# A change to a kernel

A Trainium2 kernel in raw Bass. Each change is traced through the code before it is run; then its result is given, and at the end why.

## The inputs

From the reference program:

~~~python
D_MODEL = 1024
BATCH = 1
SEQ = 1024
DEPTH = 1
DEC_BATCH = 1
DEC_SEQ = 64
PAST_LEN = 256
CHUNK = 64
Q_BLOCK = 128
RET_HEADS = 4
RET_DK = 128
RET_DV = 256
MLA_HEADS = 8
Q_LORA = 512
KV_LORA = 256
NOPE_DIM = 128
ROPE_DIM = 64
V_DIM = 128
D_FF = ((8 * D_MODEL // 3 + 255) // 256) * 256
ROPE_BASE = 10000.0
EPS = 1e-6
RET_QK_W = RET_HEADS * RET_DK
RET_V_W = RET_HEADS * RET_DV
MLA_Q_W = MLA_HEADS * (NOPE_DIM + ROPE_DIM)
MLA_KV_W = MLA_HEADS * (NOPE_DIM + V_DIM)
MLA_V_W = MLA_HEADS * V_DIM
IN_W = 2 * RET_QK_W + 2 * RET_V_W + Q_LORA + KV_LORA + ROPE_DIM + 2 * D_MODEL
kernel_name = "retnet_mla_parallel_gated_stream_step"
_drawn_inputs = setup_inputs
def setup_inputs(seed: int = 0) -> dict:
    key = jax.random.key(seed)
    ks = jax.random.split(key, 24)
    f32 = jnp.float32
    def w(k, shape, fan_in):
        return jax.random.normal(k, shape, f32) * fan_in ** -0.5
    def gain(k, shape):
        return 1.0 + 0.02 * jax.random.normal(k, shape, f32)
    return {
        "x_prompt": jax.random.normal(ks[0], (BATCH, SEQ, D_MODEL), f32),
        "x_sample": jax.random.normal(ks[1], (DEC_BATCH, DEC_SEQ, D_MODEL), f32),
        "cache_ckv": jax.random.normal(ks[2], (DEPTH, DEC_BATCH, PAST_LEN, KV_LORA), f32),
        "cache_kpe": jax.random.normal(ks[3], (DEPTH, DEC_BATCH, PAST_LEN, ROPE_DIM), f32),
        "state_ret": 0.5 * jax.random.normal(ks[4], (DEPTH, DEC_BATCH, RET_HEADS, RET_DK, RET_DV), f32),
        "norm_mix_w": gain(ks[5], (DEPTH, D_MODEL)),
        "w_in": w(ks[6], (DEPTH, D_MODEL, IN_W), D_MODEL),
        "q_norm_w": gain(ks[7], (DEPTH, Q_LORA)),
        "w_uq": w(ks[8], (DEPTH, Q_LORA, MLA_Q_W), Q_LORA),
        "kv_norm_w": gain(ks[9], (DEPTH, KV_LORA)),
        "w_ukv": w(ks[10], (DEPTH, KV_LORA, MLA_KV_W), KV_LORA),
        "ret_gn_w": gain(ks[11], (DEPTH, RET_V_W)),
        "w_ret_o": w(ks[12], (DEPTH, RET_V_W, D_MODEL), RET_V_W),
        "w_mla_o": w(ks[13], (DEPTH, MLA_V_W, D_MODEL), MLA_V_W),
        "w_out": w(ks[14], (DEPTH, D_MODEL, D_MODEL), D_MODEL),
        "norm_ffn_w": gain(ks[15], (DEPTH, D_MODEL)),
        "w_gate_up": w(ks[16], (DEPTH, D_MODEL, 2 * D_FF), D_MODEL),
        "w_down": w(ks[17], (DEPTH, D_FF, D_MODEL), D_FF),
        "norm_final_w": gain(ks[18], (D_MODEL,)),
    }
def setup_inputs(seed=0):
    import zlib
    import numpy as np
    out = dict(_drawn_inputs(seed))
    spreads = {}
    factors = {'q_norm_w': 8.0,
     'kv_norm_w': 2.734,
     'ret_gn_w': 8.0,
     'norm_ffn_w': 4.03,
     'norm_final_w': 8.358,
     'cache_ckv': 2.794,
     'cache_kpe': 3.891}
    for name, (base, spread) in spreads.items():
        noise = np.random.default_rng([zlib.crc32(name.encode()), seed]).standard_normal(out[name].shape)
        drawn = base * np.exp(spread * noise) if base else spread * noise
        out[name] = __import__('jax').numpy.asarray(drawn.astype(out[name].dtype))
    for name, factor in factors.items():
        out[name] = (out[name] * factor).astype(out[name].dtype)
    return out
~~~

## The kernel

This version passes the check below. Parts that the changes do not touch are left out, as marked.

~~~python
from contextlib import ExitStack
import concourse.bass as bass
from concourse import mybir
F32 = mybir.dt.float32
F32R = mybir.dt.float32r
ALU = mybir.AluOpType
ACT = mybir.ActivationFunctionType
AX = mybir.AxisListType
P = 128
D_MODEL = 1024
SEQ = 1024
DEC = 64
# ... lines 13 to 15 left out
RH, DK, DV = 4, 128, 256
# ... lines 17 to 27 left out
HALF = TOK // 2
# ... lines 29 to 33 left out
X_OPENS, Y_OPENS, Z_OPENS = 0, 1, 3
FIRST_ORDER = (0, 3, 2, 1, 4, 5, 6)
OCTETS, STEPS, UNITS = 6, 7, 28
GATE_RET, GATE_A, GATE_B, BRANCH_RET, BRANCH_MLA, MIX_OUT = range(OCTETS)
# ... lines 38 to 43 left out
C21, C11, C22, C12 = range(4)
# ... lines 45 to 127 left out
def build(nc, a, o):
    with ExitStack() as ctx:
# ... lines 130 to 132 left out
        def sem(name):
            return ctx.enter_context(nc.semaphore(name))
# ... lines 135 to 138 left out
        TMP = 24576
# ... lines 140 to 150 left out
        half = at("half", CON + 1600, [1])
# ... lines 152 to 229 left out
        sq = [at(f"sq{i}", TMP + 4 * HALF * i, [HALF]) for i in range(4)]
# ... lines 231 to 352 left out
        so_low = sem("so_low")
# ... lines 354 to 365 left out
        m_sum = sem("m_sum")
        sm_out, SY_OUT, SM_OUT = x_in[0:STEPS], 48 + 64, 48 + 128
# ... lines 368 to 374 stand in the diff
        tw_sum = sem("tw_sum")
        tw_high = sem("tw_high")
        tw_low = sem("tw_low")
        q_done = sem("q_done")
        x_part = sem("x_part")
# ... lines 380 to 388 left out
        y_out, Y_OUT = sm_out, [SM_OUT if s in (4, 6) else SY_OUT for s in range(STEPS)]
        s_sum_p = sem("s_sum_p")
        s_high = sem("s_high")
        s_low = sem("s_low")
# ... lines 393 to 468 left out
        def y_sum_at(e, name):
            return 4 * e + ("S3", "S1", "S2", "S4").index(name) + 1
# ... lines 471 to 476 left out
        def d_blocks(g, part_of):
            return slice(2 * part_of, min(2 * part_of + 2, DOWN_GROUPS[g]))
        def down_target(s):
            return (C11, C12, C22, C21, C11, C22, C12)[s]
        LAST_STEP = 2 * UNITS - 4
# ... lines 482 to 488 stand in the diff
            return (0, HALF) if c in (C11, C12) else (HALF, TOK)
        def tile_of(c, p):
            return p if c in (C21, C11) else p + 4
        def acc(c, p):
            c0, c1 = tail_of(c)
            return hg[:, tile_of(c, p), c0:c1]
# ... lines 495 to 500 left out
        def bm(c, p):
            return bm_pair(c, p // 2 * 2)[:, p % 2, :]
        def turn_of(o):
            return 0 if o == GATE_RET else 1
        def final_at(o, c, p):
            return 8 * turn_of(o) + (4 if c in (C11, C12) else 0) + p + 1
        def t_sum_at(o, name, p):
            return 16 * o + {"T3": 2 * p, "T2": 2 * p + 1, "T4": 8 + p, "T1": 12 + p}[name] + 1
        PIECE_OCTETS = (GATE_RET, BRANCH_RET, BRANCH_MLA, MIX_OUT)
# ... lines 510 to 515 left out
        def piece_number(o, i):
            return 16 * PIECE_OCTETS.index(o) + i + (EARLY if o in (BRANCH_MLA, MIX_OUT) else 0)
        def early_number(k):
            return 16 * PIECE_OCTETS.index(BRANCH_MLA) + k
# ... lines 520 to 525 left out
        def operand_turn(o, n):
            s, p = divmod(n, 4)
            if o == MIX_OUT and n in (7, 8):
                return STEPS * o + 3, n - 7
            if o == MIX_OUT and s == 2 or p not in (1, 2) or (o, s) == (MIX_OUT, STEPS - 1):
                return None
            return STEPS * o + s + 1, p - 1
        def operand_raw(j, part_of):
            p = 2 * part_of
            if loaded(j):
                return s_raw[j % 3][:, p:p + 2, :]
            s = j % STEPS
            c = (C11, C22, C11, C22, None, C21)[s]
# ... lines 539 to 550 stand in the diff
        def piece_quadrant(o, i):
            return ((C11, C12, C22, C21) if o == MIX_OUT else (C21, C11, C22, C12))[i // 4], i % 4
# ... lines 553 to 566 left out
        def acc_tiles(c, tiles):
            c0, c1 = tail_of(c)
            first = tile_of(c, 0)
            return hg[:, first + tiles.start:first + tiles.stop, c0:c1]
        def quadrant(c):
            c0, c1 = tail_of(c)
            return hg[:, tile_of(c, 0):tile_of(c, 0) + 4, c0:c1]
# ... lines 574 to 580 left out
        def ret_ahead(h):
# ... lines 582 to 584 left out
            ahead = {("Q", 1): n + 2, ("K", 0): n + 3, ("V", 0): n + 4}
            if h == 1:
                ahead["Q", 0] = n + 1
            if h < RH - 1:
                ahead["V", 1] = n + 5
# ... lines 590 to 603 left out
        def _(sp):
# ... lines 605 to 684 left out
            def operand_load(j):
                o, s = divmod(j, STEPS)
                source = (s_x, s_x, s_x, s_yg, s_ym, s_m)[o]
                if j > 2:
                    sp.wait_ge(oct_done, 4 * (j - 2))
                if source is s_m:
                    sp.wait_ge(sm_out[s], SM_OUT)
                elif source is s_yg:
                    sp.wait_ge(sm_out[s], SY_OUT)
                sp.dma_start(s_raw[j % 3][:, :, :], source[s]).then_inc(s_in[j % 3], 16)
            def piece_free(m):
                if m >= PIECES:
# ... lines 697 to 707 left out
                    else:
# ... lines 709 to 711 left out
                        elif u < 8:
                            sp.wait_ge(final_p, final_at(BRANCH_MLA, C11, u - 4))
                        elif u < 16:
                            sp.wait_ge(final_v, final_at(BRANCH_MLA, (C22, C12)[u // 4 - 2], u % 4))
                        else:
                            sp.wait_ge(o_copy, 12 * MIX_OUT + u - 15)
            def early_load(k):
                m = early_number(k)
                c, p = (C11, C12, C22)[k // 4], k % 4
# ... lines 721 to 723 left out
            def piece_load(o, i):
# ... lines 725 to 728 left out
                source = {GATE_RET: yr_spill[tile], BRANCH_RET: gate_spill[0, tile], BRANCH_MLA: gate_spill[1, tile],
                          MIX_OUT: a["x"][:, tile, :]}[o]
                piece_free(m)
                sp.dma_start(pieces[m % PIECES][:, :], source[:, c0:c1]).then_inc(piece_in[m % PIECES], 16)
            def first_loads(c):
                if c == 2:
                    sp.wait_ge(w_low, I_OCT)
                    for half in range(2):
                        row_load(0, 0, half)
                elif c == 5:
                    sp.wait_ge(prep_out, 16 * STEPS * 8)
                    sp.wait_ge(z_done, 9 * (RH - 1))
                    operand_load(0)
                else:
                    sp.wait_ge(p_done, p_order["R", RH - 1, "V", 8] + 1)
# ... lines 744 to 750 stand in the diff
                if o < OCTETS:
                    s, p = divmod(n, 4)
                    j = STEPS * o + s + 2
# ... lines 754 to 756 left out
                    if p == 0 and j < STEPS * OCTETS and loaded(j):
                        operand_load(j)
# ... lines 759 to 807 left out
                if late == MIX_OUT and m >= 12:
                    c, p = divmod(m - 12, 4)
                    sp.wait_ge(o_read, reads_until(MIX_OUT, m - 12))
# ... lines 811 to 813 left out
                    sp.dma_start(h_spill[tile_of(c, p), :, c0:c1], acc(c, p)).then_inc(h_out[p], 16)
# ... lines 815 to 825 left out
            def result_store(o, i, target):
                c, p = divmod(i, 4)
                c0, c1 = tail_of(c)
                sp.dma_start(target[tile_of(c, p), :, c0:c1], acc(c, p)).then_inc(c_out[c], 16)
            def operand_stores(o, p, steps):
                for s in steps:
# ... lines 832 to 838 left out
                    else:
                        sp.wait_ge(final_p if c in (C21, C11) else final_v, final_at(o, c, p))
# ... lines 841 to 847 left out
            def prep_load(q):
                if q:
                    sp.wait_ge(prep_out, 16 * STEPS * q)
# ... lines 851 to 872 left out
            for h in range(RH):
                for s in retention_steps(h):
                    if s[0] == "F":
                        items_ahead(*s[1:])
                    if s[0] == "B":
# ... lines 878 to 882 left out
                        if turn < 8 and at_turn == 3:
                            prep_store(turn, (1, 6))
# ... lines 885 to 890 stand in the diff
                        n = 9 * h + s[1]
                        c0, c1 = s[1] * P, min(TOK, (s[1] + 1) * P)
                        if s[1] == 8:
                            sp.wait_ge(state_f, 9 * h + 9)
                            sp.dma_start(o["state_s"][:, h, :], s_sample[h % 2][:, :]).then_inc(state_out[h % 2], 16)
                        sp.wait_ge(zt_copy, n + 1)
# ... lines 897 to 904 stand in the diff
            for octet in range(OCTETS):
                for n in range(UNITS):
                    octet_transfers(octet, n)
            octet_transfers(OCTETS, 0)
            sp.wait_ge(s_low, S2_AT)
# ... lines 910 to 915 left out
            def down_operand_load(j):
                g, s = divmod(j, STEPS)
# ... lines 918 to 920 left out
            def residual_load(c):
                c0, c1 = tail_of(c)
                first = tile_of(c, 0)
                sp.dma_start(quadrant(c), h_spill[first:first + 4, :, c0:c1].rearrange("t p c -> p t c")).then_inc(res_in[c], 16)
# ... lines 925 to 1004 left out
        def _(pe):
# ... lines 1006 to 1197 left out
            def octet_unit(o, s, p):
# ... lines 1199 to 1221 left out
                for half in range(2):
                    cols = slice(QUARTER * half, QUARTER * (half + 1))
                    for k in range(4):
                        if p == 0 and half == 0 and k % 2 == 0:
                            pe.wait_ge(so_low, 2 * j + k // 2 + 1)
# ... lines 1227 to 1278 left out
            def square_sums(src, upper):
                first = NORM_COLUMN + 5 * upper
                for a in range(5):
                    L = P if a < 4 else HALF - 4 * P
                    last = nc.tensor.matmul(ps[0:L, 7, first + a:first + a + 1], src[:, a * P:a * P + L], ones[:, 0:1],
                                            start=False, stop=True, skip_group_check=True)
                return last
# ... lines 1286 to 1295 left out
            for o in range(OCTETS):
                for s in range(STEPS):
# ... lines 1298 to 1302 left out
            def seven_products(pair):
                for j in FIRST_ORDER if pair == 0 else range(7):
# ... lines 1305 to 1311 stand in the diff
                        pe.wait_ge(root_done, ROOT_FFN + 2)
                    elif j == X_OPENS:
# ... lines 1314 to 1316 left out
                    elif j == Z_OPENS:
# ... lines 1318 to 1320 left out
                    th, tl, i = stationary[j]
                    out = bank_pair(name, pair)
# ... lines 1323 to 1328 stand in the diff
                                           j not in (X_OPENS, Y_OPENS, Z_OPENS))
                    last.then_inc(q_done, 1)
# ... lines 1331 to 1344 stand in the diff
            for pair in range(UP_PAIRS):
                seven_products(pair)
            def down_part(u, half):
                g, n = divmod(u, UNITS)
                s, p = divmod(n, 4)
                m, j = DOWN_GROUPS[g], STEPS * g + s
                hi, lo = d_weights(dw_hi, u), d_weights(dw_lo, u)
                cols = slice(QUARTER * half, QUARTER * (half + 1))
# ... lines 1353 to 1424 left out
        def _(act):
# ... lines 1426 to 1437 left out
            def x_squares(tiles):
                for t in tiles:
# ... lines 1440 to 1442 left out
                    nc.scalar.activation(dst[:, :], xt[:, t, :], ACT.Square).then_inc(squared, 1)
            def latent(j, groups=range(NG)):
                for g in groups:
# ... lines 1446 to 1453 left out
                    nc.scalar.activation(dst[:, c0:c1], src, ACT.Square).then_inc(c_high, 1)
# ... lines 1455 to 1543 left out
                (projection if what == "M" else ret_projection)(h, kind, g)
            def besides(n):
                if n >= 9 * RH - 5 and n != 9 * RH - 3 and n != 9 * RH - 2:
# ... lines 1547 to 1552 stand in the diff
                s, p = divmod(m, 4)
                if u < 4:
                    act.wait_ge(p_done, p_order["R", RH - 1, "K", NG - 1] + 1)
# ... lines 1556 to 1570 left out
            def operand_octet(j, part_of):
                blocks = slice(2 * part_of, 2 * part_of + 2)
                if loaded(j):
                    act.wait_ge(s_in[j % 3], 16 * loads_until(j))
                else:
                    act.wait_ge(oct_done, 4 * (j - 2))
                    name, p, o = (None, "S2", "S3", None, None, "S1", None)[j % STEPS], 2 * part_of + 1, BRANCH_MLA
                    if name:
                        act.wait_ge(m_sum, m_sum_at(o, name, p))
                    else:
                        c = (C11, C22)[j % STEPS // 3]
                        act.wait_ge(final_p if c == C11 else final_v, final_at(o, c, p))
                nc.scalar.activation(s_hi[j % 3][:, blocks, :], operand_raw(j, part_of), ACT.Copy).then_inc(so_high, 1)
# ... lines 1584 to 1676 left out
            def weights_high(pair, step):
                before = 7 * (pair - 1)
                if step == "A":
# ... lines 1680 to 1684 left out
                    else:
                        act.wait_ge(oct_done, UNITS * MIX_OUT + 20)
# ... lines 1687 to 1711 left out
            def quadrant_copy(o, c, p):
                u = UNITS * o + 4 * (C11, C12, C22).index(c) + p
                act.wait_ge(oct_done, u + 1)
                if u == 0:
                    act.wait_ge(prep_out, 16 * STEPS * 8)
# ... lines 1717 to 1722 left out
                if o == GATE_A:
                    act.wait_ge(final_p if c == C11 else final_v, final_at(GATE_RET, c, p))
# ... lines 1725 to 1728 left out
                nc.scalar.activation(quarters(acc(c, p)), octet_banks(o, p), ACT.Copy).then_inc(o_copy, 1)
            def gate_function(o, i):
                c, p = divmod(i, 4)
                function = ACT.Silu if o == GATE_RET else ACT.Sigmoid
                if c == C21:
                    act.wait_ge(oct_done, UNITS * o + 12 + p + 1)
                    if o == GATE_A:
                        act.wait_ge(final_p, final_at(GATE_RET, C21, p))
                    if o == GATE_B:
                        act.wait_ge(c_out[C21], 64)
                    nc.scalar.activation(quarters(acc(C21, p)), octet_banks(o, p), function).then_inc(c_act, 1)
                else:
                    act.wait_ge(o_read, reads_until(o, i))
                    nc.scalar.activation(acc(c, p), acc(c, p), function).then_inc(c_act, 1)
# ... lines 1743 to 1751 stand in the diff
                for bank, c0, c1 in ((6, 0, 2 * P), (7, 2 * P, HALF)):
                    ins = nc.scalar.activation(res_inv[:, first + c0:first + c1], ps[:, bank, 0:c1 - c0], ACT.Copy)
                ins.then_inc(root_done, 1)
            def residual_gain(i):
# ... lines 1756 to 1758 left out
                act.wait_ge(sq_done, i + 1)
                nc.scalar.activation(acc(c, p), acc(c, p), ACT.Copy, scale=gains[:, G_F + t:G_F + t + 1]).then_inc(h_gain, 1)
            def operand_high(j, src, blocks=slice(0, 4)):
                nc.scalar.activation(sx_hi[j][:, blocks, :], src, ACT.Copy).then_inc(s_high, 1)
            def first_operand_high(p):
                act.wait_ge(h_gain, 4 * C11 + p + 1)
                if p == 0:
                    act.wait_ge(o_copy, 12 * OCTETS)
                operand_high(0, acc(C11, p), p)
            for o in range(OCTETS):
                for n in range(UNITS):
                    g = UNITS * o + n
                    s, p = divmod(n, 4)
# ... lines 1772 to 1778 stand in the diff
                        gate_function(late, m - 12)
                    if late == MIX_OUT and m >= 12:
                        residual_square(m - 12)
                    late, m = divmod(g - 3, UNITS)
                    if late == MIX_OUT and m >= 12:
                        residual_gain(m - 12)
                    if o == MIX_OUT and 21 <= n < 25:
                        first_operand_high(n - 21)
                    if o == MIX_OUT and n == 21:
                        weights_high(0, "A")
                    if o == MIX_OUT and n == 25:
                        act.wait_ge(s_sum_p, S3_SUM_AT)
                        operand_high(4, s3_raw[:, :, :])
                    if s < 3 and o < MIX_OUT:
                        quadrant_copy(o, (C11, C12, C22)[s], p)
            weights_high(0, "B")
# ... lines 1795 to 1801 stand in the diff
            act.wait_ge(oct_done, UNITS * OCTETS)
            act.wait_ge(h_gain, 14)
            operand_high(1, acc_tiles(C12, slice(0, 2)), slice(0, 2))
# ... lines 1805 to 1822 left out
            def down_operand_high(j, part_of):
                blocks = d_blocks(j // STEPS, part_of)
                act.wait_ge(d_in[j % 3], D_IN + 16 * (j // 3 + 1))
                if j < 3 and part_of == 0:
                    act.wait_ge(q_done, 7 * (UP_PAIRS - 1) + (2, 6, 7)[j])
                nc.scalar.activation(d_hi[j % 3][:, blocks, :], d_raw[j % 3][:, blocks, :], ACT.Copy).then_inc(do_high, 1)
            def fin_square(dst, src):
                nc.scalar.activation(dst, src, ACT.Square).then_inc(fin_squared, 1)
# ... lines 1831 to 1848 left out
            def first_part(pair):
# ... lines 1850 to 1852 left out
                else:
                    act.wait_ge(sq_read, 1)
                part(p1, pair, "X")
            first_part(0)
            for pair in range(UP_PAIRS):
# ... lines 1858 to 1871 left out
                if pair == 0:
                    for tiles in (slice(0, 2), slice(2, 4)):
                        act.wait_ge(s_sum_p, S2_SUM_AT + tiles.stop)
# ... lines 1875 to 1950 left out
        def _(dve):
# ... lines 1952 to 1993 left out
            def x_sums(tiles):
                for t in tiles:
# ... lines 1996 to 1998 left out
                    nc.vector.tensor_tensor(x_sum[:, :], x_sum[:, :], square[t % 2][:, :], ALU.add).then_inc(summed, 1)
# ... lines 2000 to 2013 left out
            def latent_sum(total, j):
# ... lines 2015 to 2017 left out
                nc.vector.tensor_tensor(total[:, :], total[:, :], square[SQUARE_OF[j]][:, :], ALU.add).then_inc(summed, 1)
# ... lines 2019 to 2023 left out
            def variance(k, bank, width):
                dve.wait_ge(stat_done, 4 * k + 1)
                nc.vector.scalar_tensor_tensor(v_col[:, :], ps[:, bank, 0:TILES], 1.0 / width, eps_col[:, :],
                                               ALU.mult, ALU.add).then_inc(var_done, 1)
# ... lines 2028 to 2199 left out
            def first_octet_sums(p):
# ... lines 2201 to 2207 left out
                nc.vector.tensor_tensor(b11, t3, b11, ALU.add).then_inc(ot_sum, 1)
            def operand_octet_low(j, part_of):
                blocks = slice(2 * part_of, 2 * part_of + 2)
                dve.wait_ge(so_high, 2 * j + part_of + 1)
                low(s_lo[j % 3][:, blocks, :], operand_raw(j, part_of), s_hi[j % 3][:, blocks, :]).then_inc(so_low, 1)
# ... lines 2213 to 2224 left out
            for h in range(RH):
                gamma = 1.0 - 2.0 ** (-5.0 - h)
                for s in retention_steps(h):
# ... lines 2228 to 2239 left out
                    elif s[0] == "B":
                        state = s_prompt[h % 2] if c < 8 else s_sample[h % 2]
                        dve.wait_ge(u_done, n + 1)
                        nc.vector.scalar_tensor_tensor(state[:, :], state[:, :], gamma ** L, ps[:, 4, 0:DV],
                                                       ALU.mult, ALU.add).then_inc(state_f, 1)
# ... lines 2245 to 2251 left out
                    elif s[0] == "N":
# ... lines 2253 to 2256 left out
                                                rstd[0:L, n % 2, :], ALU.subtract, ALU.mult).then_inc(z_norm, 1)
                        if n == 9 * RH - 1:
# ... lines 2259 to 2264 stand in the diff
            def weights_low(pair, step):
                dve.wait_ge(tw_high, 5 * pair + 1 + ("A", "B", "C", "D3", "D4").index(step))
# ... lines 2267 to 2281 left out
            def result_read(o, c, p):
# ... lines 2283 to 2285 left out
                if c == C21 and o in GATES:
                    return
                dve.wait_ge(oct_done, u + 1)
                if c == C21 and o == MIX_OUT:
                    dve.wait_ge(m_sum, m_sum_at(BRANCH_MLA, "S1", p))
                    wait_piece(dve, o, 12 + p)
                    nc.vector.tensor_tensor(quarters(acc(C21, p)), bank, quarters(piece(o, 12 + p)[:, :]), ALU.add)\
                      .then_inc(o_read, 1)
                elif c == C21:
                    wait_piece(dve, o, p)
                    if o == BRANCH_RET and p == 0:
                        for s in range(STEPS):
                            dve.wait_ge(sm_out[s], SY_OUT)
                    if o == BRANCH_MLA:
                        dve.wait_ge(c_out[C21], 128)
                    dst = bm(c, p) if o == BRANCH_RET else acc(c, p)
# ... lines 2302 to 2307 left out
                else:
                    dve.wait_ge(o_copy, 12 * o + 4 * (C11, C12, C22).index(c) + p + 1)
                    nc.vector.tensor_tensor(quarters(acc(c, p)), bank, quarters(acc(c, p)), ALU.add).then_inc(o_read, 1)
            def result_scaled(c, p):
# ... lines 2312 to 2314 left out
                nc.vector.tensor_tensor(bm(c, p), acc(c, p), piece(BRANCH_RET, i)[:, :], ALU.mult).then_inc(m_gated, 1)
            def copy_scaled(k):
# ... lines 2317 to 2322 left out
                nc.vector.tensor_tensor(acc(c, p), acc(c, p), bm(c, p), ALU.add).then_inc(m_gated, 1)
            def features_final(o, c, p):
                i = 4 * c + p
                done = final_p if c in (C21, C11) else final_v
                if o == GATE_RET:
                    dve.wait_ge(c_act, i + 1)
                    wait_piece(dve, o, i)
                    nc.vector.tensor_tensor(bm(c, p), acc(c, p), piece(o, i)[:, :], ALU.mult).then_inc(done, 1)
                else:
                    dve.wait_ge(o_read, reads_until(o, i))
                    if c != C21:
                        dve.wait_ge(m_gated, 12 + 2 * (4 * (C11, C12, C22).index(c) + p) + 2)
                    term = bm(c, p) if c == C21 else piece(o, i)[:, :]
                    nc.vector.tensor_tensor(acc(c, p), acc(c, p), term, ALU.add).then_inc(done, 1)
            def residual_added(s, p):
# ... lines 2338 to 2342 left out
                if c == C22:
                    dve.wait_ge(so_low, 2 * (STEPS * o + 3) + p // 2 + 1)
                dve.wait_ge(m_sum, m_sum_at(BRANCH_MLA, "S4" if c == C12 else "S2", p))
                nc.vector.tensor_tensor(quarters(acc(c, p)), octet_banks(o, p),
                                        quarters(piece(o, 4 * s + p)[:, :]), ALU.add).then_inc(o_copy, 1)
            def first_sum(k):
                name, p = sum_of(k)
                if name == "S3":
                    dve.wait_ge(final_p, final_at(GATE_RET, C11, p))
# ... lines 2352 to 2364 left out
            def features_sums(o, name, p):
                if name == "S3":
                    dve.wait_ge(final_p, final_at(o, C11, p))
                    nc.vector.tensor_tensor(bm(C11, p), acc(C11, p), acc(C21, p), ALU.subtract).then_inc(m_sum, 1)
                elif name == "S1":
                    dve.wait_ge(final_v, final_at(o, C22, p))
                    nc.vector.tensor_tensor(bm(C21, p), acc(C21, p), acc(C22, p), ALU.add).then_inc(m_sum, 1)
                elif name == "S2":
                    dve.wait_ge(m_sum, m_sum_at(o, "S1", p))
                    nc.vector.tensor_tensor(bm(C22, p), bm(C21, p), acc(C11, p), ALU.subtract).then_inc(m_sum, 1)
                else:
                    dve.wait_ge(final_v, final_at(o, C12, p))
                    dve.wait_ge(m_sum, m_sum_at(o, "S2", p))
                    nc.vector.tensor_tensor(bm(C12, p), acc(C12, p), bm(C22, p), ALU.subtract).then_inc(m_sum, 1)
            def up_sums(name, p):
                if name == "S3":
                    dve.wait_ge(h_gain, 4 * C11 + p + 1)
                    if p == 0:
                        dve.wait_ge(ot_low, UNITS * MIX_OUT + 16)
                        dve.wait_ge(sm_out[6], SM_OUT)
                        dve.wait_ge(so_low, 2 * (STEPS * MIX_OUT + 2))
                    nc.vector.tensor_tensor(s3_raw[:, p, :], acc(C11, p), acc(C21, p), ALU.subtract).then_inc(s_sum_p, 1)
                elif name == "S1":
                    dve.wait_ge(h_gain, 4 * C22 + p + 1)
                    dve.wait_ge(s_sum_p, p + 1)
                    nc.vector.tensor_tensor(acc(C21, p), acc(C21, p), acc(C22, p), ALU.add).then_inc(s_sum_p, 1)
                elif name == "S2":
                    dve.wait_ge(s_sum_p, S3_SUM_AT + 2 * p + 1)
                    dve.wait_ge(s_low, p + 1)
                    nc.vector.tensor_tensor(acc(C11, p), acc(C21, p), acc(C11, p), ALU.subtract).then_inc(s_sum_p, 1)
                else:
                    dve.wait_ge(s_sum_p, S2_SUM_AT)
                    dve.wait_ge(s_low, (A12_AT - 2, A12_AT - 2, A12_AT - 1, A12_AT)[p])
                    nc.vector.tensor_tensor(acc(C12, p), acc(C12, p), acc(C11, p), ALU.subtract).then_inc(s_sum_p, 1)
            def operand_low(j, count, src, blocks=slice(0, 4)):
                dve.wait_ge(s_high, count)
                low(sx_lo[j][:, blocks, :], src, sx_hi[j][:, blocks, :]).then_inc(s_low, 1)
            def octet_sums_ahead(o, name, p):
# ... lines 2403 to 2408 left out
                else:
                    dve.wait_ge(ot_low, UNITS * o + p + 1)
                    dve.wait_ge(ot_sum, t_sum_at(o, "T3", p))
                    nc.vector.tensor_tensor(b11, t3, b11, ALU.add).then_inc(ot_sum, 1)
# ... lines 2413 to 2423 left out
            for o in range(OCTETS):
                for n in range(UNITS):
# ... lines 2426 to 2435 left out
                        weights_octet_low(g + 3)
                    late, m = divmod(g - 1, UNITS)
# ... lines 2438 to 2444 stand in the diff
                    if late == BRANCH_MLA and m >= 12:
                        features_final(late, (m - 12) // 4, m % 4)
# ... lines 2447 to 2449 left out
                    if o == MIX_OUT and n == 7:
                        dve.wait_ge(oct_done, UNITS * o + 8)
                        nc.vector.memset(ps[:, 7, NORM_COLUMN:NORM_COLUMN + 10], 0.0).then_inc(set_up, 1)
                    if o == MIX_OUT and 21 <= n < 25:
                        operand_low(0, n - 20, acc(C11, n - 21), n - 21)
                    if o == MIX_OUT and n == 22:
                        weights_low(0, "A")
                    if o == MIX_OUT and n == 26:
                        operand_low(4, S3_AT, s3_raw[:, :, :])
# ... lines 2459 to 2461 left out
                    elif o == MIX_OUT and s < 3:
# ... lines 2463 to 2474 left out
                    if o == MIX_OUT and 20 <= n < 24:
                        up_sums("S3", n - 20)
                    if o == MIX_OUT and n >= 24:
# ... lines 2478 to 2484 stand in the diff
            operand_low(1, A12_AT - 1, acc(C12, 2), 2)
            operand_low(1, A12_AT, acc(C12, 3), 3)
# ... lines 2487 to 2489 left out
            def gated_sum(e, name):
                dst, left, right, op = {"S3": (y_s3, y_a11[:, :], y_a21[:, :], ALU.subtract),
                                        "S1": (y_s1, y_a21[:, :], y_a22[:, :], ALU.add),
# ... lines 2493 to 2501 left out
                elif name == "S3":
                    dve.wait_ge(s_low, S4_AT)
# ... lines 2504 to 2528 left out
            def down_sums(g, name, p):
# ... lines 2530 to 2534 left out
                elif name == "T2":
                    dve.wait_ge(dw_low, UNITS * g + p + 1)
                    dve.wait_ge(dw_sum, dw_sum_at(g, "T3", p))
                    nc.vector.tensor_tensor(b11, b12, b11, ALU.add).then_inc(dw_sum, 1)
# ... lines 2539 to 2547 left out
            def down_operand_low(j, part_of):
                blocks = d_blocks(j // STEPS, part_of)
                dve.wait_ge(do_high, 3 * j + part_of + 1)
# ... lines 2551 to 2554 left out
            for pair in range(UP_PAIRS):
                n = pair + 1
                more = n < UP_PAIRS
                if pair == 0:
                    dve.wait_ge(sq_read, 2)
                    nc.vector.tensor_scalar(norm_var, ps[:, 7, NORM_COLUMN:NORM_COLUMN + 10], 1.0 / D_MODEL, EPS,
                                            ALU.mult, ALU.add).then_inc(var_done, 1)
# ... lines 2562 to 2578 left out
                nc.vector.tensor_tensor(quarters(c11[:, :]), bank_pair("Y", pair), quarters(p1[:, :]),
                                        ALU.add).then_inc(y_full, 1)
# ... lines 2581 to 2593 left out
                nc.vector.tensor_tensor(quarters(u2[:, :]), bank_pair("Z", pair), quarters(u2[:, :]),
                                        ALU.add).then_inc(z_full, 1)
# ... lines 2596 to 2623 left out
            def accumulate(u):
# ... lines 2625 to 2631 left out
                nc.vector.tensor_tensor(quarters(acc(c, p)), quarters(acc(c, p)), ps[:, 2 * p:2 * p + 2, 0:QUARTER],
                                        ALU.add).then_inc(d_free, 1)
            def accumulate_part(half, p):
# ... lines 2635 to 2637 left out
                nc.vector.tensor_tensor(hg[:, t, c0:c0 + QUARTER], hg[:, t, c0:c0 + QUARTER], ps[:, 2 * p + half, 0:QUARTER],
                                        ALU.add).then_inc(d_free, 1)
# ... lines 2640 to 2710 left out
        def _(pool):
            def add_products(r, dst, rows, width, freed, count):
# ... lines 2713 to 2715 left out
                nc.gpsimd.tensor_tensor(dst, rot_cos[0:rows, 0:width], rot_sin[0:rows, 0:width],
                                        ALU.add).then_inc(rot_sum, 1)
# ... lines 2718 to 2720 left out
            def shared_key(g):
                c0, c1 = GROUPS[g]
                pool.wait_ge(g_free, 3 * KPE_AT + g + 1)
                nc.gpsimd.tensor_tensor(kpe_out[0:ROPE, c0:c1], rot_cos[0:ROPE, 0:c1 - c0],
                                        rot_sin[0:ROPE, 0:c1 - c0], ALU.add).then_inc(kpe_added, 1)
# ... lines 2726 to 2736 left out
            def fill(what, h, kind, g):
                key = (what, h, kind, g)
                if key in rot_index:
                    c0, c1 = GROUPS[g]
                    total = {"R": rot_total, "Q": rq[h % 2], "K": rk[h % 2]}[kind]
# ... lines 2742 to 2757 left out
            def prep_sums(q, second):
# ... lines 2759 to 2761 left out
                if not second:
# ... lines 2763 to 2766 left out
                    if q:
                        pool.wait_ge(prep_out, 16 * STEPS * q)
                    nc.gpsimd.tensor_tensor(s1, a21, a22, ALU.add).then_inc(prep_done, 1)
# ... lines 2770 to 2775 left out
            def octet_sums(o, name, p):
# ... lines 2777 to 2786 left out
                elif name == "T2":
                    pool.wait_ge(ot_low, UNITS * o + p + 1)
                    pool.wait_ge(ot_sum, t_sum_at(o, "T3", p))
                    nc.gpsimd.tensor_tensor(b11, t3, b11, ALU.add).then_inc(ot_sum, 1)
            all_free(pool, ATT_END)
            for h in range(RH):
# ... lines 2793 to 2795 left out
                for s in retention_steps(h):
                    if s[0] == "F":
                        fill(*s[1:])
                    elif s[0] == "B":
# ... lines 2800 to 2802 left out
                        nc.gpsimd.tensor_scalar(veps[0:L, n % 2, :], mv[0:L, n % 2, 1:2], EPS, None, ALU.add)\
# ... lines 2804 to 2806 left out
                                                ALU.pow).then_inc(z_rstd, 1)
                        if n % 4 in (1, 2) and n < 32:
# ... lines 2809 to 2818 stand in the diff
                    pool.wait_ge(pair_in[pair % 2], 32 * (pair // 2 + 1))
                    if pair:
# ... lines 2821 to 2830 left out
            for o in range(OCTETS):
                for n in range(UNITS):
                    g = UNITS * o + n
# ... lines 2834 to 2844 stand in the diff
            nc.gpsimd.tensor_tensor(norm_inv, norm_var, norm_half, ALU.pow).then_inc(col_done, 1)
            for pair in range(UP_PAIRS):
# ... lines 2847 to 2850 left out
                nc.gpsimd.tensor_tensor(u3[:, :], u3[:, :], p5[:, :], ALU.add).then_inc(c22_done, 1)
# ... lines 2852 to 2857 left out
            def squares_total(total, k, c0, c1):
# ... lines 2859 to 2862 left out
                nc.gpsimd.tensor_tensor(total[:, c0:c1], total[:, c0:c1], fin_buffer(k)[:, 0:c1 - c0], ALU.add)\
# ... lines 2864 to 2906 left out
        for half in (halves if n[0] % 2 == 0 else halves[::-1]):
# ... lines 2908 to 2917 left out
    for first, tiles in FFN_GROUPS:
# ... lines 2919 to 2972 left out
~~~

## The check

Each version is built for the chip and then run in the instruction-level simulator with its race detector on. The run must end, and the outputs must be finite and agree with the reference within bounds. A version can fail by a data race, a semaphore race, a deadlock, NaN or inf, wrong values, a read of memory that it has not written, or a refusal by the build. The simulator fills memory that was never written with NaN and refuses most reads of bytes that still belong to an earlier tile.

## Change 1, to the kernel above

~~~diff
--- before.py
+++ after.py
@@ -368,7 +368,7 @@
         h_out, H_OUT = c_out, 128
         sq_done = sem("sq_done")
         sq_read = sem("sq_read")
-        sq_sum = sem("sq_sum")
+        sq_sum = [sem(f"sq_sum{i}") for i in range(2)]
         out_done = sem("out_done")
         h_gain = sem("h_gain")
         pair_in = [sem("pair_in0"), sem("pair_in1")]
@@ -482,7 +482,7 @@
         FIN_FIRST = UNITS + 4 * 3
         def fin_buffer(k):
             return fin_sq[k % 4]
-        A11_AT, S3_AT, S1_AT, S2_AT, A12_AT, S4_AT, A22_AT = 4, 5, 6, 7, 10, 12, 13
+        A11_AT, S3_AT, S1_AT, S2_AT, A12_AT, S4_AT, A22_AT = 4, 5, 7, 8, 11, 13, 14
         OPERAND_AT = (A11_AT, A12_AT, S2_AT, S1_AT, S3_AT, S4_AT, A22_AT)
         S3_SUM_AT, S2_SUM_AT, S4_SUM_AT = 4, 12, 16
         def tail_of(c):
@@ -539,12 +539,12 @@
             return acc_tiles(c, slice(p, p + 2)) if s in (0, 3) else bm_pair(c, p)
         def m_sum_at(o, name, p):
             return 16 * turn_of(o) + {"S3": p, "S1": 4 + 2 * p, "S2": 5 + 2 * p, "S4": 12 + p}[name] + 1
-        def square_total(i):
-            return sq[i // 4 % 2]
-        def square_buffer(i):
-            return square_total(i) if i in (0, 4) else sq[2 + (i - 1 - (i > 4)) % 2]
-        def sq_sum_at(i):
-            return i - (i > 4)
+        SQ_PLACE = {0: sq[0], 4: sq[1], 1: sq[2], 2: sq[3], 3: bm(C11, 0), 5: bm(C11, 1), 6: bm(C11, 3), 7: bm(C11, 2),
+                    8: sq[2], 9: sq[3], 10: bm(C11, 0), 11: bm(C11, 3), 12: bm(C11, 1), 13: bm(C11, 2),
+                    14: sq[2], 15: sq[3]}
+        SQ_BEFORE = {8: 1, 9: 2, 10: 3, 11: 6, 12: 5, 13: 7, 14: 8, 15: 9}
+        def sq_added(i):
+            return 16 * (1, 2, 3, 1, 2, 3, 4, 5, 6, 4, 5)[(1, 2, 3, 5, 6, 7, 8, 9, 10, 12, 13).index(i)]
         FIRST_SUMS = UNITS * GATE_A + 6
         def sum_of(k):
             return ("S3", k) if k < 4 else ("S4", k - 12) if k >= 12 else ("S2" if k % 2 else "S1", k // 2 - 2)
@@ -744,7 +744,8 @@
                     for half in range(2):
                         for r in (3, 1):
                             row_load(0, r, half)
-                    operand_load(1)
+                        if half == 0:
+                            operand_load(1)
                     for half in range(2):
                         row_load(0, 2, half)
             def octet_transfers(o, n):
@@ -885,6 +886,8 @@
                         if h == RH - 1 and s[1] in (2, 5):
                             first_loads(s[1])
                     if s == ("A", 8):
+                        if h == RH - 1:
+                            first_loads(7)
                         sp.wait_ge(state_f, 9 * h + 8)
                         sp.dma_start(o["state_p"][:, h, :], s_prompt[h % 2][:, :]).then_inc(state_out[h % 2], 16)
                     if s[0] == "Z":
@@ -897,8 +900,6 @@
                         for j in range(2):
                             sp.dma_start(yr_spill[2 * h + j, :, c0:c1],
                                          zt[n % 2][:, j, 0:c1 - c0]).then_inc(zt_out[n % 2], 16)
-                        if n == 9 * RH - 3:
-                            first_loads(7)
                 if h + 2 < RH:
                     sp.wait_ge(state_out[h % 2], 32 * (h // 2 + 1))
                     state_load(h + 2)
@@ -1305,7 +1306,7 @@
                     name = "XYXZXZX"[j]
                     pe.wait_ge(tw_low, 5 * pair + (1, 1, 2, 3, 4, 3, 5)[j])
                     if pair == 0:
-                        pe.wait_ge(s_low, OPERAND_AT[j])
+                        pe.wait_ge(s_low, OPERAND_AT[j] - (1 if j == Z_OPENS else 0))
                     if pair == 0 and j in (X_OPENS, Y_OPENS, Z_OPENS):
                         pe.wait_ge(o_read, reads_until(MIX_OUT, 4 * C12 + {X_OPENS: 0, Y_OPENS: 1, Z_OPENS: 2}[j]))
                     elif j == X_OPENS and pair == 1:
@@ -1323,6 +1324,8 @@
                     for half in range(2):
                         cols = slice(QUARTER * half, QUARTER * (half + 1))
                         for k in range(4):
+                            if pair == 0 and j == Z_OPENS and half == 0 and k == 2:
+                                pe.wait_ge(s_low, OPERAND_AT[j])
                             wh, wl = (th[:, k, :], tl[:, k, :]) if i is None else (th[:, i, k, :], tl[:, i, k, :])
                             last = product(out[:, half, :], wh, wl, sx_hi[j][:, k, cols], sx_lo[j][:, k, cols],
                                            k == 0 and j in (X_OPENS, Y_OPENS, Z_OPENS), k == 3,
@@ -1331,14 +1334,16 @@
                     if pair == 0 and j == 0:
                         pe.wait_ge(o_read, reads_until(MIX_OUT, 15))
                         pe.wait_ge(set_up, 5)
-                        pe.wait_ge(sq_sum, sq_sum_at(11))
-                        square_sums(square_total(11), 1).then_inc(sq_read, 1)
+                        pe.wait_ge(sq_done, 12)
+                        square_sums(SQ_PLACE[11], 1).then_inc(sq_read, 1)
                     if pair == 0 and j == 3:
-                        pe.wait_ge(sq_sum, sq_sum_at(13))
-                        square_sums(square_total(13), 0)
+                        pe.wait_ge(sq_sum[0], sq_added(10))
+                        square_sums(sq[0], 1)
+                        pe.wait_ge(sq_sum[1], sq_added(13))
+                        square_sums(sq[1], 0)
                         for i in (14, 15):
                             pe.wait_ge(sq_done, i + 1)
-                            last = square_sums(square_buffer(i), 0)
+                            last = square_sums(SQ_PLACE[i], 0)
                         last.then_inc(sq_read, 1)
                     if pair == 0 and j in (4, 5):
                         norm_rows(j - 4)
@@ -1547,6 +1552,8 @@
                     weights_octet({9 * RH - 5: 0, 9 * RH - 4: 1, 9 * RH - 1: 2}[n])
                 if n == 9 * RH - 1:
                     weights_octet(3)
+                    for part_of in range(2):
+                        operand_octet(1, part_of)
                     weights_octet(4)
             def weights_octet(u):
                 o, m = divmod(u, UNITS)
@@ -1743,9 +1750,12 @@
             def residual_square(i):
                 c, p = divmod(i, 4)
                 act.wait_ge(o_read, reads_until(MIX_OUT, i))
-                if i >= 3 and i != 4:
-                    act.wait_ge(sq_sum, sq_sum_at(i - 3 if i in (5, 6) else i - 2))
-                nc.scalar.activation(square_buffer(i)[:, :], acc(c, p), ACT.Square).then_inc(sq_done, 1)
+                if i in SQ_BEFORE:
+                    k = SQ_BEFORE[i]
+                    act.wait_ge(sq_sum[k // 4 % 2], sq_added(k))
+                if i == 3:
+                    act.wait_ge(so_low, 2 * (STEPS * MIX_OUT + 2) + 2)
+                nc.scalar.activation(SQ_PLACE[i][:, :], acc(c, p), ACT.Square).then_inc(sq_done, 1)
             def norm_row_copy(upper):
                 act.wait_ge(stat_done, STAT_FFN + 1 + upper)
                 first = HALF * upper
@@ -1772,7 +1782,7 @@
                     if 4 < g + 3 < UNITS * OCTETS:
                         weights_octet(g + 3)
                     ahead = operand_turn(o, n)
-                    if ahead:
+                    if ahead and ahead[0] > 1:
                         operand_octet(*ahead)
                     late, m = divmod(g - 2, UNITS)
                     if late in (GATE_RET, GATE_A, GATE_B) and m >= 12:
@@ -1795,7 +1805,10 @@
             weights_high(0, "C")
             act.wait_ge(s_sum_p, S2_SUM_AT)
             act.wait_ge(ot_low, UNITS * OCTETS)
-            operand_high(3, quadrant(C21))
+            for total in range(2):
+                act.wait_ge(sq_sum[total], sq_added((10, 12)[total]))
+            for tiles in (slice(0, 2), slice(2, 4)):
+                operand_high(3, acc_tiles(C21, tiles), tiles)
             residual_square(14)
             residual_gain(13)
             operand_high(2, quadrant(C11))
@@ -2259,6 +2272,7 @@
                             weights_octet_low(3)
                             for p in range(2):
                                 first_octet_sums(p)
+                                operand_octet_low(1, p)
                         if n == 9 * RH - 3:
                             for part_of in range(2):
                                 operand_octet_low(0, part_of)
@@ -2438,7 +2452,7 @@
                     if late == BRANCH_RET and m >= 16:
                         result_scaled((m - 12) // 4, m % 4)
                     ahead = operand_turn(o, n)
-                    if ahead:
+                    if ahead and ahead[0] > 1:
                         operand_octet_low(*ahead)
                     if late == BRANCH_MLA and m < 12:
                         copy_scaled(m)
@@ -2478,7 +2492,8 @@
                         up_sums("S1", n - 24)
                         up_sums("S2", n - 24)
             weights_low(0, "C")
-            operand_low(3, S1_AT, quadrant(C21))
+            operand_low(3, S1_AT - 1, acc_tiles(C21, slice(0, 2)), slice(0, 2))
+            operand_low(3, S1_AT, acc_tiles(C21, slice(2, 4)), slice(2, 4))
             operand_low(2, S2_AT, quadrant(C11))
             nc.vector.memset(norm_half, -0.5).then_inc(set_up, 1)
             operand_low(1, A12_AT - 2, acc_tiles(C12, slice(0, 2)), slice(0, 2))
@@ -2809,10 +2824,10 @@
                             prep_sums(n // 4, n % 4 == 2)
             def squares_added(i):
                 pool.wait_ge(sq_done, i + 1)
-                if sq_sum_at(i) > 1:
-                    pool.wait_ge(sq_sum, sq_sum_at(i) - 1)
-                total = square_total(i)
-                nc.gpsimd.tensor_tensor(total[:, :], total[:, :], square_buffer(i)[:, :], ALU.add).then_inc(sq_sum, 1)
+                total = i // 4 % 2
+                if sq_added(i) > 16:
+                    pool.wait_ge(sq_sum[total], sq_added(i) - 16)
+                nc.gpsimd.dma_start(sq[total][:, :], SQ_PLACE[i][:, :], accum_op=ALU.add).then_inc(sq_sum[total], 16)
             def weight_sums(pair, step):
                 b11, b21, b12, b22 = (raw_row(pair, i) for i in range(4))
                 if step == 0:
@@ -2834,11 +2849,11 @@
                     if n < 2 and o == 0:
                         octet_sums(0, "T3", n + 2)
                         octet_sums(0, "T2", n + 2)
-                    if o == MIX_OUT and n >= 15 and n - 14 not in (4, 14):
+                    if o == MIX_OUT and n >= 15 and n - 14 not in (4, 11):
                         squares_added(n - 14)
                     if o == MIX_OUT and n == 17:
                         weight_sums(0, 0)
-                    if o == MIX_OUT and n == 23:
+                    if o == MIX_OUT and n == 21:
                         weight_sums(0, 1)
             pool.wait_ge(var_done, 4)
             pool.wait_ge(set_up, 6)
~~~

### Trace

1. The hunks in order.
- `sq_sum` becomes two semaphores.
- Operand counts from S1 on rise by one.
- `SQ_PLACE`, `SQ_BEFORE` and `sq_added` replace the square rotation; they touch `sq[0..3]` and `bm(C11, 0..3)`.
- SP: `operand_load(1)` goes between the row-load halves, and `first_loads(7)` moves to ("A", 8) of the last head.
- PE: the Z opening waits S1 by halves. Square 11 is read directly after j=0, and `sq[0]`, `sq[1]`, 14 and 15 after j=3.
- ACT: operand 1 is split early, `residual_square` gets new waits, turn 1 is dropped from the loop, and operand 3 is split in two behind `sq_sum` waits.
- DVE: the matching operand 1 and operand 3 lows.
- Pool: the adds become accumulating DMAs, 11 is no longer added, and `weight_sums(0, 1)` moves from n=23 to n=21.

2. Is every square counted once, on the right token half? C21 and C22 are the upper tail, C11 and C12 the lower. Total `i // 4 % 2` is 0 for 0-3 and 8-11, and 1 for 4-7 and 12-15. Pool runs i=1,2,3,5,6,7,8,9,10,12,13. `sq[0]` thus holds 0,1,2,3,8,9,10, and `square_sums(SQ_PLACE[11], 1)` supplies the last upper term. `sq[1]` holds 4-7, 12 and 13, and 14 and 15 follow with `upper` 0. All sixteen are counted.

3. Do the semaphore values match? Total 0 adds 1,2,3,8,9,10 at 16,32,48,64,80,96. Total 1 adds 5,6,7,12,13 at 16,32,48,64,80. Each later DMA is issued after `pool.wait_ge(sq_sum[total], sq_added(i) - 16)`, so one DMA at a time is in flight per semaphore and per total. The Trainium skill (DMA: Bandwidth & Descriptors) asks an accumulating DMA to wait for the earlier DMA on the same bytes, and says that only the full 16 means landed; both hold. It also places accumulation on the GpSimd queue, where this one is. No intermediate count is waited on.

4. Is the first value present before an add? Add 1 waits `sq_done` 2, after square 0 wrote `sq[0]`. Add 5 waits 6, after square 4 wrote `sq[1]`. Both closed by `pool.wait_ge(sq_done, i + 1)`.

5. Reuse of square buffers. 8 takes `sq[2]` after add 1 (16 on total 0), 9 takes `sq[3]` after add 2 (32), and 10 takes `bm(C11, 0)` after add 3 (48). 11 takes `bm(C11, 3)` after add 6 (32 on total 1), 12 takes `bm(C11, 1)` after add 5 (16), and 13 takes `bm(C11, 2)` after add 7 (48). 14 and 15 wait adds 8 and 9 (64, 80 on total 0). Every overwrite follows a landed DMA.

6. Is `bm(C11, p)` still an operand when square 3 lands there? It is read for step 2 of MIX_OUT, j=37. The new wait is `so_low` at 2·37+2 = 76, which covers both halves, and the DVE low reads the raw operand last. Squares 5, 6 and 7 follow on the same ACT queue.

7. Could the ACT waits block? Before operand 3, ACT waits 96 and 64, needing squares up to 12. The last loop trip, n=27, has m=25 and issues square 13, so Pool can reach both. Square 14 needs 64 on total 0, already met. No cycle.

8. Operand counts. Highs are A11 1-4, S3 5, S1 6-7, S2 8, A12 9-11. DVE lows follow the same order: `S1_AT - 1` = 6, then 7, 8, 9, 10, 11. PE waits 6 at Z opening and 7 before k=2 of half 0; blocks 0-1 are in count 6 and blocks 2-3 in 7. Later uses are symbolic.

9. Operand 1 of the first octet. `operand_turn(0, 1)` and `(0, 2)` yield j=1 and are now skipped on ACT and DVE; both emit it before the loop, parts 0 then 1, giving `so_high` and `so_low` 3 and 4. ACT waits `s_in[1]`, fed by `operand_load(1)`. The moved `first_loads(7)` keeps its `p_done` wait. Which bytes `s_raw[1]` shares is in left-out lines.

10. `weight_sums(0, 1)` at n=21 comes after `squares_added(7)` and keeps its internal waits; step 0 is still before it. No printed line makes it circular.

11. Who may overwrite `sq[0]`, and when? For pair 0, `first_part` has `act.wait_ge(sq_read, 1)` and then `part(p1, pair, "X")`. In the passing code `sq_read` 1 came from `square_sums(square_total(11), 1)`, which is the read of `sq[0]`. Could the wait guard a PSUM bank instead? X opens after the read of C12 p=0, banks 0 and 1; the square sums write bank 7. No bank is shared. Could it guard `sq[1]`, `sq[2]` or `sq[3]`? In the passing code these were still used by squares 12 to 15 until `sq_read` 2, so the first count could not release them. The buffer released by count 1 is `sq[0]`, so `p1` very probably lies over it.

12. What does count 1 mean after the change? It now follows `square_sums(SQ_PLACE[11], 1)`, which reads `bm(C11, 3)`. The read of `sq[0]` is `square_sums(sq[0], 1)` after product j=3, whose completion is announced first by `sq_read` 2. FIRST_ORDER is 0, 3, 2: PE signals q_done 1 and `sq_read` 1, then works through all of j=3 before it reads `sq[0]`. ACT earlier waited `sq_sum[0]` ≥ 96, which orders `p1` behind the DMA writes but not before the PE read. The p1 part must be taken from X after j=0 and before j=2 adds to it, so q_done 1 is its natural count.

13. Does something else order them? ACT lines 1805-1822 and the body of `part` are left out, as is the address of `p1`. No printed ACT wait before `first_part` needs product 3 finished; `first_part` was left unchanged by the diff.

14. The new places 11 in `bm(C11, 3)` and 13 in `bm(C11, 2)` have a similar question against `sx_hi` and `sx_lo`. The waits for 10 and 12 before operand 3 suggest that only `bm(C11, 0..1)` is overlaid there; addresses are left out, so this stays open.

15. Weighing: counts, DMA ordering, reuse and operand splits close. The one guard whose meaning moved is `sq_read` 1: it once released `sq[0]` and now does not, while ACT still writes `p1` on it. With the overlap inferred in step 11, the ACT write and the PE read of `sq[0]` are unordered, which the race detector would report before any wrong norm shows. The forecast is a data race, with doubt left by the unprinted address of `p1`.

Verdict before the run: it fails with a data race (chance of passing: 38 in 100).

### Result

The version failed with a data race.

~~~text
RaceCondition: Single-core race (core 0)
READ(sq0_186) without proper synchronization with prior op WRITE(p1_215) which is Activation instruction #979, but this READ is only synchronized with Activation instructions through #972.
Prior Instruction I-20012 : ACT Activation wait:S[sq_read]>=1 out=[dt.float32@p1_215_set:[[544, 128], [1, 544]]] in=[dt.float32@ps_set:[[4096, 128], [512, 2], [1, 272]], 0, 1, 0] func=ActivationFunctionType.Copy  update:S[x_part]++1
Current Instruction I-11562 :  PE Matmult wait:S[sq_sum0]>=96 out=[dt.float32@ps_set+4069:[[4096, 128], [1, 1]]] in=[dt.float32@ones_61_set:[[128, 128], [1, 1]], dt.float32@sq0_186_set:[[544, 128], [1, 128]]] start_tensor_calc=False stop_tensor_calc=True tile_size=(128, 128) tile_position=(0, 0) 
~~~

## Trying a fix

Steps 11 and 12 found this fault. The message confirms it: Activation I-20012 writes `p1` at `sq_read` 1, over `sq0`, which PE I-11562 reads only at `sq_sum0` 96. Count 1 must again follow that read, so it moves ahead of the increment.

~~~diff
--- before.py
+++ after.py
@@ -1336,8 +1336,8 @@
                         pe.wait_ge(set_up, 5)
                         pe.wait_ge(sq_done, 12)
-                        square_sums(SQ_PLACE[11], 1).then_inc(sq_read, 1)
+                        square_sums(SQ_PLACE[11], 1)
+                        pe.wait_ge(sq_sum[0], sq_added(10))
+                        square_sums(sq[0], 1).then_inc(sq_read, 1)
                     if pair == 0 and j == 3:
-                        pe.wait_ge(sq_sum[0], sq_added(10))
-                        square_sums(sq[0], 1)
                         pe.wait_ge(sq_sum[1], sq_added(13))
                         square_sums(sq[1], 0)
~~~

Both upper-half reads now precede `sq_read` 1, so the `p1` write follows the `sq[0]` read. The reads of `sq[1]`, 14 and 15 still precede count 2. The wait for 96 now holds PE before product 3, but ACT already needs 96 before operand 3, so no new cycle appears. The sums and counts stay the same. The remaining risk is a second race over the unprinted overlays of `bm(C11, 2)` or `bm(C11, 3)`, which the first could have hidden. Chance of passing: 82 in 100.

The patched version passed the check.

The run confirms that with both upper-half reads ahead of `sq_read` 1 no race remains in the simulator, the doubt over `bm(C11, 2)` and `bm(C11, 3)` included; the patched version was not run on a chip. The patch cures the fault by putting the read of `sq[0]` before the increment. Product 3 already needed the adds up to square 10, because ACT waits for 96 before it makes the high part of operand 3. "Count 1 must again follow that read" is too strict: `act.wait_ge(sq_read, 2)` in `first_part` would order the write too.

## Why change 1 failed

Engines are ordered only by semaphores, and a count protects a buffer only if its increment follows the last read of it. The Trainium skill (PSUM) says that engine-attached updates fire on completion, so an increment on the last matmul that reads `sq[0]` is enough. Before the change `square_total(11)` was `sq[0]`, so count 1 followed the right read.

A chip would be exposed too: its engines are unsynchronized, and `p1` could replace the squares before PE sums them, giving wrong norm factors; not run.

The trace in hindsight. The forecast was right. Step 12 decided it, resting on step 11, which inferred the overlap of `p1` and `sq[0]` without their addresses. The message confirms the overlap, and that step 13's left-out ACT lines hold no ordering that saves the read. Steps 9, 10 and 14 rest partly on left-out lines. The places of squares 11 and 13, which step 14 left open, are unchanged in the patched version, and the simulator passed it.

To carry over. When a change moves a read across a semaphore increment, or changes which buffer is read before it, find each wait on that count and the buffer its waiter overwrites, and check that the increment still follows the last read of that buffer or that another wait orders the overwrite after it.
